# A change to a kernel

A Trainium2 kernel in raw Bass for eight cores. Each change is traced through the code before it is run; then its result is given, and at the end why.

## The inputs

From the reference program:

~~~python
D_MODEL = 1024
BATCH = 8
SEQ = 2048
DEPTH = 1
D_CONF = D_MODEL // 2
D_SC = D_MODEL // 2
GROUP = 128
CONF_KERNEL = 31
SC_KERNEL = 3
N_BRANCH = 2
D_FF = int(math.ceil(8 * D_MODEL / 3 / 256) * 256)
D_IN = 2 * D_CONF + 3 * D_SC + N_BRANCH * D_MODEL
RMS_EPS = 1e-6
LN_EPS = 1e-5
kernel_name = "hybrid_conformer_shortconv_gated_adaln_block"
def setup_inputs(seed: int = 0) -> dict:
    key = jax.random.key(seed)
    ks = jax.random.split(key, 24)
    L, D = DEPTH, D_MODEL
    n = lambda k, shape, s: (jax.random.normal(k, shape, jnp.float32) * s)
    return {
        "x": n(ks[0], (BATCH, SEQ, D), 1.0),
        "c": n(ks[1], (BATCH, D), 1.0),
        "w_ada": n(ks[2], (L, D, 6 * D), 0.3 * D ** -0.5),
        "b_ada": n(ks[3], (L, 6 * D), 0.02),
        "norm1_g": 1.0 + n(ks[4], (L, D), 0.02),
        "w_in": n(ks[5], (L, D, D_IN), D ** -0.5),
        "b_glu": n(ks[6], (L, 2 * D_CONF), 0.02),
        "conf_dw_w": n(ks[7], (L, CONF_KERNEL, D_CONF), CONF_KERNEL ** -0.5),
        "conf_dw_b": n(ks[8], (L, D_CONF), 0.02),
        "conf_ln_g": 1.0 + n(ks[9], (L, D_CONF), 0.02),
        "conf_ln_b": n(ks[10], (L, D_CONF), 0.02),
        "conf_w_out": n(ks[11], (L, D_CONF, D), D_CONF ** -0.5),
        "conf_b_out": n(ks[12], (L, D), 0.02),
        "sc_dw_w": n(ks[13], (L, SC_KERNEL, D_SC), SC_KERNEL ** -0.5),
        "sc_w_out": n(ks[14], (L, D_SC, D), D_SC ** -0.5),
        "b_gate": n(ks[15], (L, N_BRANCH * D), 0.02),
        "w_o": n(ks[16], (L, D, D), D ** -0.5),
        "norm2_g": 1.0 + n(ks[17], (L, D), 0.02),
        "w_gu": n(ks[18], (L, D, 2 * D_FF), D ** -0.5),
        "w_down": n(ks[19], (L, D_FF, D), D_FF ** -0.5),
        "final_g": 1.0 + n(ks[20], (D,), 0.02),
    }
~~~

## The kernel

This version passes the check below. Parts that the changes do not touch are left out, as marked.

~~~python
from contextlib import ExitStack
import numpy as np
import concourse.bass as bass
import concourse.mybir as mybir
from concourse.bass_utils import run_bass_kernel_spmd
F32 = mybir.dt.float32
BF16 = mybir.dt.bfloat16
ALU = mybir.AluOpType
AF = mybir.ActivationFunctionType
ENGS = ("pe", "act", "dve", "pool", "sp")
NCORES = 8
S = 2048
TU = 512
NR = 4
KD = 8
KF = 22
NV = 260
FGROUPS = [(0, 4), (4, 10), (10, 16), (16, 22)]
C_BADA, C_G1, C_BGLU, C_DWB, C_LNG, C_LNB, C_CBO, C_BGATE, C_G2, C_GF, C_DWW, C_SCW, C_EPSR, C_EPSL = (
    0, 48, 56, 64, 68, 72, 76, 84, 100, 108, 116, 244, 256, 257)
class Buf:
    __slots__ = ("name", "w", "r", "lo", "hi", "ov", "excl")
    def __init__(self, name, lo=None, hi=None):
        self.name = name
        self.excl = False
        self.w = None
        self.r = {}
        self.lo = lo
        self.hi = hi
        self.ov = []
class Sched:
    def __init__(self, nc):
        self.nc = nc
        self.ops = {e: [] for e in ENGS}
        self.cnt = {e: 0 for e in ENGS}
        self.known = {e: {} for e in ENGS}
        self.sems = {}
        self.dma_cnt = {}
        self.ibufs = []
    def add_sem(self, key, handle):
        self.sems[key] = handle
    def buf(self, name, lo=None, hi=None):
        b = Buf(name, lo, hi)
        if lo is not None:
            for o in self.ibufs:
                if o.lo < hi and lo < o.hi:
                    o.ov.append(b)
                    b.ov.append(o)
            self.ibufs.append(b)
        return b
    def _need(self, eng, tok):
        if tok is None:
            return
        key, val = tok
        if key == "pe" and eng == "pe":
            return
        if self.known[eng].get(key, 0) >= val:
            return
        self.known[eng][key] = val
        h = self.sems[key]
        self.ops[eng].append(lambda e, h=h, val=val: e.wait_ge(h, val))
# ... lines 62 to 78 left out
    def _mark(self, tok, reads, writes):
        for b in reads:
            if b.r.get(tok[0], 0) < tok[1]:
                b.r[tok[0]] = tok[1]
        for b in writes:
            b.w = tok
            b.r = {}
    def op(self, eng, fn, reads=(), writes=()):
        self.deps(eng, reads, writes)
        self.cnt[eng] += 1
        tok = (eng, self.cnt[eng])
        h = self.sems[eng]
        self.ops[eng].append(lambda e, fn=fn, h=h: fn(e).then_inc(h, 1))
        self._mark(tok, reads, writes)
    def pe_group(self, fns, reads=(), writes=()):
        self.deps("pe", reads, writes)
        self.cnt["pe"] += 1
        tok = ("pe", self.cnt["pe"])
        h = self.sems["pe"]
        for f in fns[:-1]:
            self.ops["pe"].append(lambda e, f=f: f(e))
        self.ops["pe"].append(lambda e, f=fns[-1], h=h: f(e).then_inc(h, 1))
        self._mark(tok, reads, writes)
    def dma(self, eng, semkey, fn, reads=(), writes=()):
        self.deps(eng, reads, writes)
        self.dma_cnt[semkey] = self.dma_cnt.get(semkey, 0) + 16
        tok = (semkey, self.dma_cnt[semkey])
        h = self.sems[semkey]
        self.ops[eng].append(lambda e, fn=fn, h=h: fn(e).then_inc(h, 16))
        self._mark(tok, reads, writes)
        return tok
    def dma_group(self, eng, semkey, fns, reads=(), writes=()):
        self.deps(eng, reads, writes)
        h = self.sems[semkey]
        for fn in fns:
            self.dma_cnt[semkey] = self.dma_cnt.get(semkey, 0) + 16
            self.ops[eng].append(lambda e, fn=fn, h=h: fn(e).then_inc(h, 16))
        tok = (semkey, self.dma_cnt[semkey])
        self._mark(tok, reads, writes)
        return tok
    def wait_tok(self, eng, tok):
        self._need(eng, tok)
    def emit(self):
        with self.nc.Block() as block:
            @block.tensor
            def _(e):
                for f in self.ops["pe"]:
                    f(e)
            @block.scalar
            def _(e):
                for f in self.ops["act"]:
                    f(e)
            @block.vector
            def _(e):
                for f in self.ops["dve"]:
                    f(e)
            @block.gpsimd
            def _(e):
                for f in self.ops["pool"]:
                    f(e)
            @block.sync
            def _(e):
                for f in self.ops["sp"]:
                    f(e)
def build_nc():
    nc = bass.Bass("TRN2", target_bir_lowering=False)
    din = lambda n, s: nc.dram_tensor(n, s, F32, kind="ExternalInput").ap()
    xc_d = din("xc", [NR, 128, KD * TU])
    cb_d = din("cb", [128, 1024])
    wada_d = din("wada", [128, 48 * 1024])
# ... lines 149 to 153 left out
    out_d = nc.dram_tensor("outT", [1024, S], F32, kind="ExternalOutput").ap()
    with ExitStack() as st:
        NARENA = 53200
        arena = st.enter_context(nc.sbuf_tensor("arena", [128, NARENA], F32))
        ps = st.enter_context(nc.psum_tensor("ps", [128, 8 * TU], F32))
        sch = Sched(nc)
        for e in ENGS:
            sch.add_sem(e, st.enter_context(nc.semaphore("s_" + e)))
        def dsem(name):
            sch.add_sem(name, st.enter_context(nc.semaphore(name)))
            return name
        def f32ap(off, n):
            assert off % 4 == 0 and off + 4 * n <= NARENA * 4, (off, n)
            return arena[:, off // 4: off // 4 + n]
        def bfap(off, n):
            assert off % 4 == 0 and n % 2 == 0 and off + 2 * n <= NARENA * 4, (off, n)
            return arena[:, off // 4: off // 4 + n // 2].bitcast(BF16)
        O_XS, O_H, O_VEC, O_CST, O_MOD, O_GM, O_BP = 0, 65536, 98304, 99344, 100176, 100368, 100432
        M = 100480
# ... lines 173 to 180 left out
        B_xs = [[sch.buf("xs%d_%d" % (k, r), O_XS + (r * KD + k) * 2048, O_XS + (r * KD + k + 1) * 2048)
                 for r in range(NR)] for k in range(KD)]
        B_xq = [[sch.buf("xq%d_%d" % (k, q), O_XS + (3 * KD + k) * 2048 + q * 1024, O_XS + (3 * KD + k) * 2048 + q * 1024 + 1024)
                 for q in range(2)] for k in range(KD)]
        B_h = [[sch.buf("h%d_%d" % (k, r), O_H + (k * S + r * TU) * 2, O_H + (k * S + (r + 1) * TU) * 2)
                for r in range(NR)] for k in range(KD)]
        B_vec = sch.buf("vecs", O_VEC, O_VEC + NV * 4)
        B_cst = sch.buf("cst", O_CST, O_CST + 832)
# ... lines 189 to 191 left out
        def mbuf(name, off, nbytes):
            return sch.buf(name, M + off, M + off + nbytes)
        SLOT_OFF = {"A": 0, "B": 8192, "C": 65536, "D": 73728, "CWO": 97536, "SWO": 49280, "E": 49280, "F": 41088}
# ... lines 195 to 197 left out
        def xbuf(name, off, nbytes):
            return sch.buf(name, off, off + nbytes)
        UW, XW = 32 + S, 520
        O_U, O_X, O_ST, O_S = 0, 16640, 33280, 64768
        upad = bfap(O_U, 4 * UW)
        B_upad0 = [xbuf("upad%d" % j, O_U + j * UW * 2, 64) for j in range(4)]
        B_u = [[xbuf("u%d_%d" % (j, r), O_U + (j * UW + 32 + r * TU) * 2, TU * 2) for r in range(NR)] for j in range(4)]
        xsh = bfap(O_X, 16 * XW)
        B_xsh = xbuf("xsh", O_X, 16 * XW * 2)
        stap = bfap(O_ST, 128 * 32)
        B_stap = xbuf("stap", O_ST, 128 * 64)
        sbuf_s = bfap(M + O_S, 4 * S)
        B_s = [[mbuf("s%d_%d" % (j, r), O_S + (j * S + r * TU) * 2, TU * 2) for r in range(NR)] for j in range(4)]
        O_C32, O_CBF, O_CSQ, O_MEAN, O_SQV2, O_RSTD2 = 41472, 49664, 53760, 57856, 59904, 61952
        O_T1, O_SIG = 57472, 97536
# ... lines 213 to 226 left out
        orow = f32ap(O_CSQ, 128)[0:1, :]; B_orow = xbuf("orow", O_CSQ, 512)
        srow = f32ap(O_CBF, TU); B_srow = xbuf("srow", O_CBF, 2048)
        sel = f32ap(M + O_SMALL, 2); B_sel = mbuf("sel", O_SMALL, 8)
        shb = bfap(O_C32, 32 * KD); B_shb = xbuf("shb", O_C32, 64 * KD)
        bgl = f32ap(M + O_SMALL + 32, 8); B_bgl = mbuf("bgl", O_SMALL + 32, 32)
        O_RAW = ([O_H + 7 * 4096 + 2048] + [O_ST + i * 2048 for i in range(4)] + [O_CSQ + i * 2048 for i in range(5)] +
# ... lines 233 to 235 left out
        XST_OFF = [M + 16384, M + 32768, O_X, M + O_S]
        xst = [f32ap(o, KD * TU) for o in XST_OFF]
        B_xst = [[xbuf("xst%d_%d" % (r, k), XST_OFF[r] + k * 2048, 2048) for k in range(KD)] for r in range(NR)]
        sq1 = [bfap(O_C32 + i * 1024, TU) for i in range(8)]; B_sq1 = [xbuf("sq1_%d" % i, O_C32 + i * 1024, 1024) for i in range(8)]
        rs1 = [f32ap(M + O_RS1 + i * 2048, TU) for i in range(2)]; B_rs1 = [mbuf("rs1_%d" % i, O_RS1 + i * 2048, 2048) for i in range(2)]
        class NT:
            pass
        def norm_temps(base, sqbase, tag):
            t = NT()
            sqo = [o + i * 1024 for o in sqbase for i in range(8)]
            t.sq = [bfap(M + o, TU) for o in sqo]
            t.B_sq = [mbuf(tag + "sq%d" % i, o, 1024) for i, o in enumerate(sqo)]
            t.rstd = [f32ap(M + base + i * 2048, TU) for i in range(2)]
            t.B_rstd = [mbuf(tag + "rstd%d" % i, base + i * 2048, 2048) for i in range(2)]
            t.tmp = [f32ap(M + base + 4096 + i * 2048, TU) for i in range(2)]
            t.B_tmp = [mbuf(tag + "tmp%d" % i, base + 4096 + i * 2048, 2048) for i in range(2)]
            return t
        NT_N = norm_temps(94208, (86016, 102400), "n")
        NOT = 8
        ot_i = {"i": 0}
        otile_sem = [dsem("d_ot%d" % i) for i in range(NOT)]
        NT_F = norm_temps(94208, (86016, 102400), "f")
# ... lines 258 to 261 left out
        O_CVP, O_GCS, O_ACC, O_V = 16384, 32896, 36992, 81152
        CW = 2 + S
        cvp = [f32ap(M + O_CVP + i * 8256, CW) for i in range(2)]
        B_cvp0 = [mbuf("cvp0_%d" % i, O_CVP + i * 8256, 8) for i in range(2)]
        B_cvp = [[mbuf("cvp%d_%d" % (i, r), O_CVP + i * 8256 + (2 + r * TU) * 4, TU * 4) for r in range(NR)] for i in range(2)]
        gcs = [f32ap(M + O_GCS + i * 2048, TU) for i in range(2)]; B_gcs = [mbuf("gcs%d" % i, O_GCS + i * 2048, 2048) for i in range(2)]
        acc = [f32ap(M + O_ACC + i * 2048, TU) for i in range(2)]; B_acc = [mbuf("acc%d" % i, O_ACC + i * 2048, 2048) for i in range(2)]
        vbuf = bfap(M + O_V, 4 * S)
        B_v = [[mbuf("v%d_%d" % (j, r), O_V + (j * S + r * TU) * 2, TU * 2) for r in range(NR)] for j in range(4)]
        O_MIX, O_GSB, O_GY = 16384, 57472, 105728
        mixed = bfap(M + O_MIX, KD * S)
        B_mix = [[mbuf("mix%d_%d" % (m, r), O_MIX + (m * S + r * TU) * 2, TU * 2) for r in range(NR)] for m in range(KD)]
        gsb = [f32ap(M + O_GSB + i * 2048, TU) for i in range(2)]; B_gsb = [mbuf("gsb%d" % i, O_GSB + i * 2048, 2048) for i in range(2)]
        gy = [f32ap(M + O_GY + i * 2048, TU) for i in range(2)]; B_gy = [mbuf("gy%d" % i, O_GY + i * 2048, 2048) for i in range(2)]
        O_AB, O_SG = 16384, 81920
        abuf = [bfap(M + O_AB + g * 6 * 4096, 6 * S) for g in range(2)]
        B_ab = [[[mbuf("ab%d_%d_%d" % (g, jj, r), O_AB + g * 24576 + (jj * S + r * TU) * 2, TU * 2) for r in range(NR)]
                 for jj in range(6)] for g in range(2)]
        sg = [f32ap(M + O_SG + i * 2048, TU) for i in range(2)]; B_sg = [mbuf("sg%d" % i, O_SG + i * 2048, 2048) for i in range(2)]
        bank = [ps[:, b * TU:(b + 1) * TU] for b in range(8)]
        B_bank = [sch.buf("bank%d" % b) for b in range(8)]
# ... lines 283 to 285 left out
        def next_bank():
            b = ring["i"] % 6
            ring["i"] += 1
            return b
        def R(r):
            return slice(r * TU, (r + 1) * TU)
        def vcol(c):
            return vecs[:, c:c + 1]
        def ACT(out, in_, func, reads, writes, bias=None, scale=None):
            kw = {}
            if bias is not None:
                kw["bias"] = bias
            if scale is not None:
                kw["scale"] = scale
            sch.op("act", lambda e: e.activation(out=out, in_=in_, func=func, **kw), reads=reads, writes=writes)
        def TT(out, in0, in1, op, reads, writes, eng="dve"):
            sch.op(eng, lambda e: e.tensor_tensor(out=out, in0=in0, in1=in1, op=op), reads=reads, writes=writes)
        def STT(out, in0, scalar, in1, op0, op1, reads, writes, accum_out=None):
            if accum_out is None:
                sch.op("dve", lambda e: e.scalar_tensor_tensor(out=out, in0=in0, scalar=scalar, in1=in1, op0=op0, op1=op1),
                       reads=reads, writes=writes)
            else:
                sch.op("dve", lambda e: e.scalar_tensor_tensor(out=out, in0=in0, scalar=scalar, in1=in1, op0=op0, op1=op1,
                                                               accum_out=accum_out), reads=reads, writes=writes)
        def TS(out, in0, scalar1, op0, reads, writes):
            sch.op("dve", lambda e: e.tensor_scalar(out=out, in0=in0, scalar1=scalar1, scalar2=None, op0=op0),
                   reads=reads, writes=writes)
        def MM(b, pairs, reads):
            fns = []
            n = len(pairs)
            for i, (lt, rh) in enumerate(pairs):
                fns.append(lambda e, lt=lt, rh=rh, i=i: e.matmul(bank[b], lhsT=lt, rhs=rh, start=(i == 0), stop=(i == n - 1)))
            sch.pe_group(fns, reads=reads, writes=[B_bank[b]])
        def load_slot(slot, src, ncols=4096):
            dst = slot_ap[slot][:, 0:ncols]
            return sch.dma("pool", slot_sem[slot], lambda e: e.dma_start(out=dst, in_=src), writes=[slot_buf[slot]])
        s_vec, s_cst, s_cb = dsem("d_vec"), dsem("d_cst"), dsem("d_cb")
        s_x = [[dsem("d_x%d_%d" % (r, q)) for q in range(2)] for r in range(NR)]
        s_w8h = [[dsem("d_w8h%d_%d" % (i, q)) for q in range(2)] for i in range(3)]
        B_slh = [[mbuf("slh%d_%d" % (i, q), SLOT_OFF["ABE"[i]] + q * 4096, 4096) for q in range(2)] for i in range(3)]
        outT3 = out_d.rearrange("(k p) t -> p k t", p=128)
        def load_x(r, q):
            h = 4 * TU
            return sch.dma("sp", s_x[r][q], lambda e: e.dma_start(out=xst[r][:, q * h:(q + 1) * h], in_=xc_d[r][:, q * h:(q + 1) * h]),
                           writes=[B_xst[r][k] for k in range(q * 4, q * 4 + 4)])
        def load_half(i, q):
            dst = slot_ap["ABE"[i]][:, q * 2048:(q + 1) * 2048]
            return sch.dma("pool", s_w8h[i][q], lambda e: e.dma_start(out=dst, in_=w8_d[i][:, q * 2048:(q + 1) * 2048]),
                           writes=[B_slh[i][q]])
        sch.op("dve", lambda e: e.memset(orow, 1.0), writes=[B_orow])
        for u in range(2):
            for hh in range(2):
                sch.op("dve", lambda e, u=u, hh=hh: e.memset(sel[64 * hh:64 * hh + 64, u:u + 1], 1.0 / 32.0 if u == hh else 0.0), writes=[B_sel])
        sch.dma("sp", s_cb, lambda e: e.dma_start(out=crow, in_=cb_d[0:1, :]), writes=[B_crow])
        sch.dma("sp", s_vec, lambda e: e.dma_start(out=vecs, in_=vecs_d), writes=[B_vec])
# ... lines 341 to 343 left out
        def build_stap():
            o3 = stap.rearrange("p (q c) -> p q c", c=32)
            wj = vecs[:, C_DWW:C_DWW + 128]
            i3 = bass.AP(ident32.tensor, ident32.offset, [list(ident32.ap[0]), [0, 128], [1, 32]])
            w3 = bass.AP(wj.tensor, wj.offset, [list(wj.ap[0]), [1, 128], [0, 32]])
            sch.op("dve", lambda e: e.tensor_tensor(out=o3, in0=i3, in1=w3, op=ALU.mult),
                   reads=[B_cst, B_vec], writes=[B_stap])
        s_xsh = dsem("d_xsh")
        def load_xsh(r):
            fns = []
            for i in range(4):
                for p in range(4):
                    c0 = 24 + r * TU - 8 * p
                    dst = xsh[32 * p:32 * p + 32, :].rearrange("p (j c) -> p j c", j=4)[:, :, i * XW:(i + 1) * XW]
                    src = upad[32 * i:32 * i + 32, :].rearrange("p (j c) -> p j c", j=4)[:, :, c0:c0 + XW]
                    fns.append(lambda e, dst=dst, src=src: e.dma_start(out=dst, in_=src))
            return sch.dma_group("sp", s_xsh, fns, reads=[B_u[j][r] for j in range(4)] +
                          [(B_u[j][r - 1] if r > 0 else B_upad0[j]) for j in range(4)], writes=[B_xsh])
        for q in range(2):
            MM(q, [(orow, crow[:, q * 512:(q + 1) * 512])], [B_orow, B_crow])
            ACT(cact[:, q * 512:(q + 1) * 512], bank[q], AF.Silu, [B_bank[q]], [B_cact])
        sch.op("dve", lambda e: e.memset(mod, 0.0), writes=[B_mod])
        STT(bp1, vecs[:, C_BADA + 8:C_BADA + 16], 1.0, vecs[:, C_G1:C_G1 + 8], ALU.add, ALU.mult, [B_vec], [B_bp1])
        def ada_finish(lo, hi):
            TT(mod[:, lo:hi], mod[:, lo:hi], vecs[:, C_BADA + lo:C_BADA + hi], ALU.add, [B_mod, B_vec], [B_mod])
# ... lines 369 to 371 left out
        def crit_load(n):
            i = n % KD
            return sch.dma("sp", wada_sem[i], lambda e: e.dma_start(out=wada[i], in_=wada_d[:, n * 1024:(n + 1) * 1024]), writes=[B_wada[i]])
        def crit_scale(k):
            STT(wada[k], wada[k], 1.0, cact, ALU.mult, ALU.mult, [B_wada[k], B_cact], [B_wada[k], B_sc[k]], accum_out=mod[:, 8 + k:9 + k])
            STT(gm[:, k:k + 1], mod[:, 8 + k:9 + k], vecs[:, C_G1 + k:C_G1 + k + 1], bp1[:, k:k + 1], ALU.mult, ALU.add,
                [B_sc[k], B_bp1, B_vec], [B_gmc[k]])
        def crit_shift(k):
            STT(wada[k], wada[k], 1.0, cact, ALU.mult, ALU.mult, [B_wada[k], B_cact], [B_wada[k], B_sh[k]], accum_out=mod[:, k:k + 1])
            TT(mod[:, k:k + 1], mod[:, k:k + 1], vecs[:, C_BADA + k:C_BADA + k + 1], ALU.add, [B_sh[k], B_vec], [B_sh[k]])
        def in_sq(r, dve=()):
            for k in range(KD):
                xk = xst[r][:, k * TU:(k + 1) * TU]
                if k in dve:
                    TT(sq1[k], xk, xk, ALU.mult, [B_xst[r][k]], [B_sq1[k]])
                else:
                    ACT(sq1[k], xk, AF.Square, [B_xst[r][k]], [B_sq1[k]])
        def in_red(r, b):
            fns = [lambda e, k=k: e.matmul(bank[b], lhsT=ones_d, rhs=sq1[k], start=(k == 0), stop=(k == KD - 1))
                   for k in range(KD)]
            sch.pe_group(fns, reads=list(B_sq1) + [B_cst], writes=[B_bank[b]])
            ACT(rs1[r % 2], bank[b], AF.Ln, [B_bank[b], B_vec], [B_rs1[r % 2]], bias=vcol(C_EPSR))
            ACT(rs1[r % 2], rs1[r % 2], AF.Exp, [B_rs1[r % 2]], [B_rs1[r % 2]], scale=-0.5)
        def in_tmp(r, k):
            xk = xst[r][:, k * TU:(k + 1) * TU]
            TT(xk, xk, rs1[r % 2], ALU.mult, [B_xst[r][k], B_rs1[r % 2]], [B_xst[r][k]])
        def in_hs(r, k):
            out = hbuf[:, k * S + r * TU: k * S + (r + 1) * TU]
            ACT(out, xst[r][:, k * TU:(k + 1) * TU], AF.Copy, [B_xst[r][k], B_gmc[k]], [B_h[k][r]], scale=gm[:, k:k + 1])
        def in_h(r, k, eng):
            xk = xst[r][:, k * TU:(k + 1) * TU]
            out = hbuf[:, k * S + r * TU: k * S + (r + 1) * TU]
            if eng == "act":
                ACT(out, xk, AF.Identity, [B_xst[r][k], B_gmc[k], B_sh[k]], [B_h[k][r]],
                    bias=mod[:, k:k + 1], scale=gm[:, k:k + 1])
            else:
                sch.op(eng, lambda e: e.tensor_scalar(out=out, in0=xk, scalar1=gm[:, k:k + 1], scalar2=mod[:, k:k + 1],
                                                      op0=ALU.mult, op1=ALU.add),
                       reads=[B_xst[r][k], B_gmc[k], B_sh[k]], writes=[B_h[k][r]])
        def xpiece(k, p):
            r, c0, n = p
            return xs[:, (r * KD + k) * TU + c0:(r * KD + k) * TU + c0 + n], (B_xs[k][r] if n == TU else B_xq[k][c0 // 256])
        def norm_apply(p, pi, k, mode, last=False):
# ... lines 415 to 418 left out
            if mode == "final":
# ... lines 420 to 422 left out
                if last and k in (1, 5):
                    TT(ot, xk, rstd, ALU.mult, [B_x, B_rstd], [B_ot[o]], eng="pool")
                    ACT(ot, ot, AF.Copy, [B_ot[o], B_vec], [B_ot[o]], scale=vcol(C_GF + k))
                else:
                    STT(ot, xk, vcol(C_GF + k), rstd, ALU.mult, ALU.mult, [B_x, B_rstd, B_vec], [B_ot[o]])
# ... lines 428 to 441 left out
        def norm_pipe(pieces, order, unit, mode, filler=None, pops=1, lag=2):
            t = NT_F if mode == "final" else NT_N
            G = 4 if mode == "final" else 2
# ... lines 445 to 450 left out
            def slot(m, pi, f32=False):
                s = (pi % 2) * 8 + m
                return (t.sq32 if f32 else t.sq)[s][:, 0:pieces[pi][2]], t.B_sq[s]
            def alone(m, pi):
                return m in ends[pi] and (m == 0 or m - 1 in ends[pi])
            def head(m, pi):
                while m > 0 and m - 1 not in ends[pi]:
                    m -= 1
                return m
            def sq(m, pi):
                xk, B_x = xpiece(m, pieces[pi])
                s, B_s = slot(m, pi, wide and not alone(m, pi))
                ACT(s, xk, AF.Square, [B_x], [B_s])
                if m == 0 or m - 1 in ends[pi]:
                    if m in ends[pi]:
                        reds.append((m, pi))
                else:
                    adds.append((m, pi))
            def add_tiles():
                while adds:
                    m, pi = adds.pop(0)
                    (s0, B0), (s1, B1) = slot(m - 1, pi, wide), slot(m, pi, wide)
                    if m in ends[pi]:
                        o, B_o = slot(head(m, pi), pi) if wide else (s1, B1)
                        TT(o, s0, s1, ALU.add, [B0, B1], [B_o])
                        reds.append((m, pi))
                    else:
                        TT(s1, s0, s1, ALU.add, [B0, B1], [B1])
# ... lines 479 to 482 left out
                nred[pi] += 1
                sch.pe_group([lambda e: e.matmul(bank[b][:, 0:n], lhsT=ones_d, rhs=s, start=first, stop=last)],
                             reads=[B_s, B_cst], writes=[B_bank[b]])
                if last:
                    rs, B_rs = t.rstd[pi % 2][:, 0:n], t.B_rstd[pi % 2]
                    ACT(rs, bank[b][:, 0:n], AF.Ln, [B_bank[b], B_vec], [B_rs], bias=vcol(C_EPSR))
                    ACT(rs, rs, AF.Exp, [B_rs], [B_rs], scale=-0.5)
                    for k in range(KD):
                        tasks.append(lambda k=k: norm_apply(pieces[pi], pi, k, mode, last=(pi == len(pieces) - 1)))
            def pop(n):
                for _ in range(n):
                    if tasks:
                        tasks.pop(0)()
            due = []
            def step(i):
                while due and due[0][0] <= i:
                    red(*due.pop(0)[1])
            def collect(i, d):
                while reds:
                    due.append((i + d, reds.pop(0)))
            i = 0
            for (m, pi) in order:
                unit(m, pieces[pi])
                step(i)
                d = lag if pieces[pi][2] == TU else lag + 1
                add_tiles()
                collect(i, max(1, d - 1) if G > 1 else d)
                sq(m, pi)
                collect(i, d)
                pop(pops)
                i += 1
            if filler is not None:
                state = {"u": 0}
                def after():
                    state["u"] += 1
                    add_tiles()
                    collect(0, 0)
                    if state["u"] == 2:
                        step(10 ** 9)
                    pop(2)
                filler(after)
            add_tiles()
            collect(0, 0)
            step(10 ** 9)
            pop(len(tasks))
        def stages():
            def hk(k, r):
                return hbuf[:, k * S + r * TU: k * S + (r + 1) * TU]
            def w8pairs(slot, blk, r):
                return [(slot_ap[slot][:, kt * 512 + blk * 128: kt * 512 + (blk + 1) * 128], hk(kt, r)) for kt in range(KD)]
            def w8h_unit(i, blk, r):
                c0 = (blk // 2) * 2048 + (blk % 2) * 128
                return ([(slot_ap["ABE"[i]][:, c0 + kt * 256: c0 + kt * 256 + 128], hk(kt, r)) for kt in range(KD)],
                        h_reads(r) + [B_slh[i][blk // 2]])
            def h_reads(r):
                return [B_h[k][r] for k in range(KD)]
            load_x(1, 0)
            load_x(1, 1)
            tok_sc = [crit_load(8 + k) for k in range(KD)]
            tok_sh = [None] * KD
            sch.wait_tok("pool", (s_x[0][0], 16))
            load_half(0, 0)
            load_half(0, 1)
            for jj in range(4):
                sch.op("pool", lambda e, jj=jj: e.memset(upad[:, jj * UW: jj * UW + 32], 0.0), writes=[B_upad0[jj]])
            sch.wait_tok("pool", tok_sc[5])
            load_half(1, 0)
            load_half(1, 1)
            in_sq(0, dve=(1, 3, 5, 7))
            in_red(0, 7)
            for k in range(KD):
                in_tmp(0, k)
            in_sq(1, dve=(5, 7))
            in_red(1, 7)
            lag = {2: (0,), 3: (1, 2), 4: (3, 4), 5: (5,), 6: (6,), 7: (7,)}
            def stream(k, r):
                for blk in range(4):
                    lt = slot_ap["A"][:, k * 512 + blk * 128: k * 512 + (blk + 1) * 128]
                    b = r * 4 + blk
                    sch.pe_group([lambda e, b=b, lt=lt: e.matmul(bank[b], lhsT=lt, rhs=hk(k, r), start=(k == 0), stop=(k == KD - 1))],
                                 reads=[B_h[k][r], B_slh[0][k // 4]], writes=[B_bank[b]])
            for k in range(KD):
                crit_scale(k)
                tok_sh[k] = crit_load(k)
                if k == 1:
                    for kk in range(4):
                        in_tmp(1, kk)
                elif k == 2:
                    for kk in range(4, KD):
                        in_tmp(1, kk)
                in_hs(0, k)
                stream(k, 0)
                for kk in lag.get(k, ()):
                    in_hs(1, kk)
                    stream(kk, 1)
            gl = {"i": 0}
            def raw_out(j, r, q, b):
                n = r * 8 + j * 2 + q
                if n % 4 == 1:
                    sch.op("dve", lambda e: e.tensor_copy(out=raw[n], in_=bank[b]), reads=[B_bank[b]], writes=[B_raw[n]])
                else:
                    ACT(raw[n], bank[b], AF.Copy, [B_bank[b]], [B_raw[n]])
            def u_raw(j, r):
                for q in range(2):
                    b = next_bank()
                    MM(b, *w8h_unit(1, (j % 2) * 2 + q, r))
                    raw_out(j, r, q, b)
            def glu_raw(j, r):
                i = gl["i"] % 2
                gl["i"] += 1
                n = r * 8 + j * 2
                ACT(sig[i], raw[n], AF.Sigmoid, [B_raw[n], B_bgl], [B_sig[i]], bias=bgl[:, 4 + j:5 + j])
                STT(upad[:, j * UW + 32 + r * TU: j * UW + 32 + (r + 1) * TU], raw[n + 1], bgl[:, j:j + 1], sig[i], ALU.add, ALU.mult,
                    [B_raw[n + 1], B_sig[i], B_bgl], [B_u[j][r]])
            def shift_rows():
                w0 = slot_ap["A"].rearrange("p (k c) -> p k c", c=512)
                w1 = slot_ap["B"].rearrange("p (q k c) -> p k q c", q=2, c=256)
                fns = []
                for kk in range(4):
                    for g in range(4):
                        k = (g % 2) * 4 + kk
                        rhs = w0[:, k] if g < 2 else w1[:, k]
                        fns.append(lambda e, g=g, k=k, kk=kk, rhs=rhs: e.matmul(
                            bank[6][32 * g:32 * g + 32, :], lhsT=shb[:, k * 32:(k + 1) * 32], rhs=rhs, start=(kk == 0), stop=(kk == 3)))
                sch.pe_group(fns, reads=[B_shb] + B_slh[0] + B_slh[1], writes=[B_bank[6]])
                ACT(srow, bank[6], AF.Copy, [B_bank[6]], [B_srow])
            def shift_cols():
                sch.pe_group([lambda e, n=n: e.matmul(bank[7][:, 2 * n:2 * n + 2], lhsT=srow[:, n * 128:(n + 1) * 128], rhs=sel,
                                                      start=True, stop=True) for n in range(4)],
                             reads=[B_srow, B_sel], writes=[B_bank[7]])
                cols = bank[7][:, 0:8].rearrange("p (j q u) -> p q u j", q=2, u=2)
                for q, c0 in ((1, 0), (0, 4)):
                    o3, v3 = [a[:, c:c + 4].rearrange("p (u j) -> p u j", u=2) for a, c in ((bgl, c0), (vecs, C_BGLU + c0))]
                    TT(o3, cols[:, q], v3, ALU.add, [B_bank[7], B_vec], [B_bgl])
            crit_shift(0)
            crit_shift(1)
            for r in range(2):
                for blk in range(4):
                    raw_out(blk // 2, r, blk % 2, r * 4 + blk)
            sch.wait_tok("pool", tok_sh[3])
            tok_e = load_half(2, 0)
            load_half(2, 1)
            crit_shift(2)
            crit_shift(3)
            u_raw(2, 0)
            crit_shift(4)
            u_raw(3, 0)
            for k in range(4):
                in_h(0, k, "act")
            crit_shift(5)
            u_raw(2, 1)
            in_h(0, 4, "act")
            in_h(0, 5, "act")
            crit_shift(6)
            in_h(0, 6, "act")
            u_raw(3, 1)
            crit_shift(7)
            m8 = mod[:, 0:KD]
            mrep = bass.AP(m8.tensor, m8.offset, [list(m8.ap[0]), [1, KD], [0, 32]])
            sch.op("dve", lambda e: e.tensor_copy(out=shb.rearrange("p (k c) -> p k c", c=32), in_=mrep), reads=list(B_sh), writes=[B_shb])
            in_h(0, 7, "act")
            for k in range(KD):
                in_h(1, k, ("act", "dve", "act", "act", "dve", "act", "dve", "act")[k])
            load_slot("F", w8_d[3])
            sch.wait_tok("sp", tok_e)
            load_x(2, 0)
            load_x(2, 1)
            sch.wait_tok("sp", (slot_sem["F"], sch.dma_cnt[slot_sem["F"]]))
            load_x(3, 0)
            load_x(3, 1)
            shift_rows()
            def glu(j, r, b1, b2):
                i = gl["i"] % 2
                gl["i"] += 1
                ACT(sig[i], bank[b1], AF.Sigmoid, [B_bank[b1], B_vec], [B_sig[i]], bias=vcol(C_BGLU + 4 + j))
                STT(upad[:, j * UW + 32 + r * TU: j * UW + 32 + (r + 1) * TU], bank[b2], vcol(C_BGLU + j), sig[i], ALU.add, ALU.mult,
                    [B_bank[b2], B_sig[i], B_vec], [B_u[j][r]])
            def u_unit(j, r):
                blk = (j % 2) * 2
                b1 = next_bank()
                b2 = next_bank()
                for (b, bk) in ((b1, blk), (b2, blk + 1)):
                    if j < 2:
                        MM(b, w8pairs("A", bk, r), h_reads(r) + [B_slh[0][0], B_slh[0][1]])
                    else:
                        MM(b, *w8h_unit(1, bk, r))
                glu(j, r, b1, b2)
            def conv_a(r, hook=None):
                for j in range(4):
                    b = next_bank()
                    fns = []
                    for m in range(8):
                        for i in range(4):
                            g = j * 4 + i
                            fns.append(lambda e, b=b, g=g, i=i, m=m: e.matmul(
                                bank[b][32 * i:32 * i + 32, :], lhsT=stap[:, (g * 8 + m) * 32:(g * 8 + m + 1) * 32],
                                rhs=xsh[:, g * XW + 8 - m: g * XW + 8 - m + TU], start=(m == 0), stop=(m == 7)))
                    sch.pe_group(fns, reads=[B_stap, B_xsh], writes=[B_bank[b]])
                    ACT(c32[:, j * TU:(j + 1) * TU], bank[b], AF.Identity, [B_bank[b], B_vec], [B_c32[j]], bias=vcol(C_DWB + j))
                    ACT(csq[:, j * TU:(j + 1) * TU], bank[b], AF.Square, [B_bank[b], B_vec], [B_csq[j]], bias=vcol(C_DWB + j))
                    if j % 2 == 1:
                        TT(cbf[:, j * TU:(j + 1) * TU], c32[:, (j - 1) * TU:j * TU], c32[:, j * TU:(j + 1) * TU], ALU.add,
                           [B_c32[j - 1], B_c32[j]], [B_cbf[j]])
                        TT(csq[:, j * TU:(j + 1) * TU], csq[:, (j - 1) * TU:j * TU], csq[:, j * TU:(j + 1) * TU], ALU.add,
                           [B_csq[j - 1], B_csq[j]], [B_csq[j]])
                    if hook is not None:
                        hook(j)
                if r + 1 < NR:
                    return load_xsh(r + 1)
            pend = []
            def step():
                if pend:
                    pend.pop(0)()
            def flush():
                while pend:
                    step()
            def conv_b(r):
                def st_a():
                    for (bb, src, B_src) in ((6, cbf, B_cbf), (7, csq, B_csq)):
                        MM(bb, [(ones_c, src[:, j * TU:(j + 1) * TU]) for j in (1, 3)], [B_src[1], B_src[3], B_cst])
                    ACT(mean_sb, bank[6], AF.Identity, [B_bank[6]], [B_mean])
                    STT(sqv2, mean_sb, -1.0, mean_sb, ALU.mult, ALU.mult, [B_mean], [B_sqv2])
                    TT(sqv2, bank[7], sqv2, ALU.add, [B_bank[7], B_sqv2], [B_sqv2])
                def st_b():
                    ACT(sqv2, sqv2, AF.Ln, [B_sqv2, B_vec], [B_sqv2], bias=vcol(C_EPSL))
                    ACT(rstd2, sqv2, AF.Exp, [B_sqv2], [B_rstd2], scale=-0.5)
                def st_j(j):
                    i = j % 2
                    TT(t1[i], c32[:, j * TU:(j + 1) * TU], mean_sb, ALU.subtract, [B_c32[j], B_mean], [B_t1[i]])
                    TT(t1[i], t1[i], rstd2, ALU.mult, [B_t1[i], B_rstd2], [B_t1[i]])
                    ACT(sbuf_s[:, j * S + r * TU: j * S + (r + 1) * TU], t1[i], AF.Silu, [B_t1[i], B_vec], [B_s[j][r]],
                        bias=vcol(C_LNB + j), scale=vcol(C_LNG + j))
                pend.append(st_a)
                pend.append(st_b)
                for j in range(4):
                    pend.append(lambda j=j: st_j(j))
            O_BG = 32768
            NRG = 4
            cactG = f32ap(O_BG, 1024); B_cactG = xbuf("cactG", O_BG, 4096)
            junkG = [f32ap(O_BG + 4096 + i * 4096, 1024) for i in range(2)]
            B_junkG = [xbuf("junkG%d" % i, O_BG + 4096 + i * 4096, 4096) for i in range(2)]
            ringG = [f32ap(O_BG + 12288 + i * 4096, 1024) for i in range(NRG)]
            B_ringG = [xbuf("ringG%d" % i, O_BG + 12288 + i * 4096, 4096) for i in range(NRG)]
            ringG_sem = [dsem("d_ringG%d" % i) for i in range(NRG)]
            B_modc = {n: sch.buf("modc%d" % n, O_MOD + n * 4, O_MOD + n * 4 + 4) for n in range(16, 48)}
            s_cG = dsem("d_cactG")
            bg = {"dma": 0, "n": 0}
            def bg_dma():
                c = bg["dma"]
                if c >= 32:
                    return
                bg["dma"] += 1
                i, n = c % NRG, 16 + c
                sch.dma("sp", ringG_sem[i], lambda e: e.dma_start(out=ringG[i], in_=wada_d[:, n * 1024:(n + 1) * 1024]),
                        writes=[B_ringG[i]])
            def bg_init():
                sch.dma("sp", s_cG, lambda e: e.dma_start(out=cactG, in_=cb_d), writes=[B_cactG])
                for _ in range(NRG):
                    bg_dma()
            def bg_step():
                c = bg["n"]
                if c >= 32:
                    return
                bg["n"] += 1
                i, n = c % NRG, 16 + c
                if c == 0:
                    ACT(cactG, cactG, AF.Silu, [B_cactG], [B_cactG])
                STT(junkG[c % 2], ringG[i], 1.0, cactG, ALU.mult, ALU.mult, [B_ringG[i], B_cactG], [B_junkG[c % 2], B_modc[n]],
                    accum_out=mod[:, n:n + 1])
                bg_dma()
                if c == 7:
                    ada_finish(16, 24)
                elif c == 31:
                    ada_finish(24, 48)
                    sch.op("dve", lambda e: e.scalar_tensor_tensor(out=gm[:, 8:16], in0=mod[:, 32:40], scalar=1.0,
                                                                   in1=vecs[:, C_G2:C_G2 + 8], op0=ALU.add, op1=ALU.mult),
                           reads=[B_mod, B_vec], writes=[B_gm])
            sc_slots = ["E", "F", "A"]
            sc = {"i": 0}
            def sc_mm(b, unit, r):
                if unit[0] == "E":
                    MM(b, *w8h_unit(2, unit[1], r))
                else:
                    MM(b, w8pairs(unit[0], unit[1], r), h_reads(r) + [slot_buf[unit[0]]])
            def sc_unit(j, r, hooks=(None, None)):
                if r == 0:
                    sch.op("pool", lambda e, j=j: e.memset(cvp[j % 2][:, 0:2], 0.0), writes=[B_cvp0[j % 2]])
                cv = cvp[j % 2]
                units = []
                for q in range(3):
                    seq = j * 3 + q
                    units.append((sc_slots[seq // 4], seq % 4))
                i = sc["i"] % 2
                sc["i"] += 1
                b = next_bank()
                sc_mm(b, units[0], r)
                ACT(gcs[i], bank[b], AF.Identity, [B_bank[b]], [B_gcs[i]])
                if hooks[0] is not None:
                    hooks[0]()
                b = next_bank()
                sc_mm(b, units[1], r)
                TT(cv[:, 2 + r * TU: 2 + (r + 1) * TU], bank[b], gcs[i], ALU.mult, [B_bank[b], B_gcs[i]], [B_cvp[j % 2][r]])
                rd = [B_cvp[j % 2][r]] + ([B_cvp[j % 2][r - 1]] if r > 0 else [B_cvp0[j % 2]])
                ACT(acc[i], cv[:, r * TU + 2: r * TU + 2 + TU], AF.Identity, rd + [B_vec], [B_acc[i]], scale=vcol(C_SCW + j * 3 + 2))
                step()
                STT(acc[i], cv[:, r * TU + 1: r * TU + 1 + TU], vcol(C_SCW + j * 3 + 1), acc[i], ALU.mult, ALU.add,
                    rd + [B_vec, B_acc[i]], [B_acc[i]])
                STT(acc[i], cv[:, r * TU: r * TU + TU], vcol(C_SCW + j * 3), acc[i], ALU.mult, ALU.add,
                    rd + [B_vec, B_acc[i]], [B_acc[i]])
                if hooks[1] is not None:
                    hooks[1]()
                b = next_bank()
                sc_mm(b, units[2], r)
                TT(vbuf[:, j * S + r * TU: j * S + (r + 1) * TU], bank[b], acc[i], ALU.mult, [B_bank[b], B_acc[i]], [B_v[j][r]])
                step()
            def in_apply(r, ks=range(KD)):
                for k in ks:
                    in_tmp(r, k)
                    in_h(r, k, "pool" if k in (1, 4) else "act")
            sc_unit(0, 0, (shift_cols, None))
            glu_raw(0, 0)
            sc_unit(0, 1)
            in_sq(2, dve=(7,))
            glu_raw(1, 0)
            def hook2():
                in_red(2, 6)
                in_apply(2)
            sc_unit(1, 0, (None, hook2))
            glu_raw(2, 0)
            glu_raw(3, 0)
            sc_unit(1, 1)
            for j in range(4):
                glu_raw(j, 1)
            load_xsh(0)
            build_stap()
            u_unit(0, 2)
            in_sq(3)
            u_unit(1, 2)
            u_unit(2, 2)
            in_red(3, 7)
            in_apply(3)
            u_unit(3, 2)
            conv_a(0)
            conv_b(0)
            for j in range(4):
                u_unit(j, 3)
                step()
                if j == 1:
                    load_slot("A", w8_d[4])
            load_slot("B", w8_d[5])
            flush()
            sc_unit(0, 2)
            sc_unit(0, 3)
            conv_a(1)
            conv_b(1)
            sc_unit(1, 2)
            sc_unit(1, 3)
            load_slot("SWO", w4_d[1])
            sc_unit(2, 0)
            flush()
            conv_a(2)
            conv_b(2)
            for r in range(1, NR):
                sc_unit(2, r)
            flush()
            load_slot("CWO", w4_d[0])
            conv_a(3)
            conv_b(3)
            for r in range(NR):
                sc_unit(3, r)
            flush()
            bg_init()
            load_slot("A", w8_d[6])
            def reload_x(r):
                sch.dma("sp", s_xr[r], lambda e: e.dma_start(out=xs[:, r * 4096:(r + 1) * 4096], in_=xc_d[r]),
                        writes=[B_xs[k][r] for k in range(KD)])
            gate_slots = ["B", "A", "B", "A"]
            for m in range(KD):
                gi = m // 2
                slot = gate_slots[gi]
                blkA, blkB = (m % 2) * 2, (m % 2) * 2 + 1
                for r in range(NR):
                    b = next_bank()
                    MM(b, w8pairs(slot, blkA, r), h_reads(r) + [slot_buf[slot]])
                    ACT(gsb[0], bank[b], AF.Sigmoid, [B_bank[b], B_vec], [B_gsb[0]], bias=vcol(C_BGATE + m))
                    b = next_bank()
                    MM(b, [(slot_ap["CWO"][:, kt * 1024 + m * 128: kt * 1024 + (m + 1) * 128], sbuf_s[:, kt * S + r * TU: kt * S + (r + 1) * TU])
                           for kt in range(4)], [B_s[kt][r] for kt in range(4)] + [slot_buf["CWO"]])
                    i = r % 2
                    STT(gy[i], bank[b], vcol(C_CBO + m), gsb[0], ALU.add, ALU.mult, [B_bank[b], B_gsb[0], B_vec], [B_gy[i]])
                    b = next_bank()
                    MM(b, w8pairs(slot, blkB, r), h_reads(r) + [slot_buf[slot]])
                    ACT(gsb[1], bank[b], AF.Sigmoid, [B_bank[b], B_vec], [B_gsb[1]], bias=vcol(C_BGATE + 8 + m))
                    b = next_bank()
                    MM(b, [(slot_ap["SWO"][:, kt * 1024 + m * 128: kt * 1024 + (m + 1) * 128], vbuf[:, kt * S + r * TU: kt * S + (r + 1) * TU])
                           for kt in range(4)], [B_v[kt][r] for kt in range(4)] + [slot_buf["SWO"]])
                    TT(gsb[1], bank[b], gsb[1], ALU.mult, [B_bank[b], B_gsb[1]], [B_gsb[1]])
                    TT(mixed[:, m * S + r * TU: m * S + (r + 1) * TU], gsb[1], gy[i], ALU.add, [B_gsb[1], B_gy[i]], [B_mix[m][r]])
                    if m > 0 or r > 0:
                        bg_step()
                    if m == KD - 1 and r == 0:
                        bg_step()
                if m in (1, 2):
                    reload_x(m - 1)
                if m == 1:
                    load_slot("B", w8_d[7])
                if m == 3:
                    load_slot("A", w8_d[8])
                if m == 5:
                    load_slot("B", w8_d[9])
            assert bg["n"] == 32
            reload_x(2)
            reload_x(3)
            load_slot("A", w8_d[10])
            load_slot("C", w8_d[11])
            load_slot("D", w8_d[12])
            def wo_unit(m, p):
                r = p[0]
                slot = "B" if m < 4 else "A"
                b = next_bank()
                MM(b, [(slot_ap[slot][:, kt * 512 + (m % 4) * 128: kt * 512 + (m % 4 + 1) * 128],
                        mixed[:, kt * S + r * TU: kt * S + (r + 1) * TU]) for kt in range(KD)],
                   [B_mix[kt][r] for kt in range(KD)] + [slot_buf[slot]])
                xk, B_x = xpiece(m, p)
                STT(xk, bank[b], mod[:, 16 + m:17 + m], xk, ALU.mult, ALU.add, [B_bank[b], B_mod, B_x], [B_x])
            ffn_slots = ["C", "D", "B", "A"]
            fs = {"i": 0, "next_gu": 13, "next_wd": 0}
            gu_slot = {}
            gu_done = set()
            fcnt = {"i": 0}
            def gu_unit(g, j, r):
                j0, j1 = FGROUPS[g]
                q = j // 2
                if q not in gu_slot:
                    slot = ffn_slots[fs["i"] % 4]
                    fs["i"] += 1
                    if q >= 2:
                        load_slot(slot, w8_d[11 + q])
                    gu_slot[q] = slot
                slot = gu_slot[q]
                blk = (j % 2) * 2
                i = fcnt["i"] % 2
                fcnt["i"] += 1
                b = next_bank()
                MM(b, w8pairs(slot, blk, r), h_reads(r) + [slot_buf[slot]])
                ACT(sg[i], bank[b], AF.Silu, [B_bank[b]], [B_sg[i]])
                b = next_bank()
                MM(b, w8pairs(slot, blk + 1, r), h_reads(r) + [slot_buf[slot]])
                jj = j - j0
                TT(abuf[g % 2][:, jj * S + r * TU: jj * S + (r + 1) * TU], bank[b], sg[i], ALU.mult,
                   [B_bank[b], B_sg[i]], [B_ab[g % 2][jj][r]])
                gu_done.add((j, r))
            def fill(after):
                for (j, rr) in [(0, 0), (1, 0), (0, 1), (1, 1), (2, 0), (3, 0), (2, 1), (3, 1), (0, 2), (1, 2)]:
                    gu_unit(0, j, rr)
                    after()
            full = [(r, 0, TU) for r in range(NR)]
            wo_order = ([(m, 0) for m in range(4)] + [(m, 1) for m in range(4)] + [(m, 0) for m in range(4, KD)] +
                        [(m, 1) for m in range(4, KD)] + [(m, r) for r in (2, 3) for m in range(KD)])
            norm_pipe(full, wo_order, wo_unit, 2, filler=fill)
            def gu_stage(g):
                j0, j1 = FGROUPS[g]
                if g == 0:
                    order = [(j, r) for r in range(NR) for j in (0, 1)] + [(j, r) for j in range(2, j1) for r in range(NR)]
                else:
                    order = [(j, r) for j in range(j0, j1) for r in range(NR)]
                for (j, r) in order:
                    if (j, r) not in gu_done:
                        gu_unit(g, j, r)
            def wd_slot(g, half):
                slot = ffn_slots[fs["i"] % 4]
                fs["i"] += 1
                load_slot(slot, wd_d[g * 2 + half], ncols=3072)
                return slot
# ... lines 957 to 972 left out
            def down_stage(g):
                parts = [(g, [wd_slot(g, 0), wd_slot(g, 1)])]
                for m in range(KD):
                    for r in range(NR):
                        down_unit(parts, m, (r, 0, TU))
            def down_last():
                s = [wd_slot(g, half) for half in range(2) for g in (2, 3)]
                parts = [(2, [s[0], s[2]]), (3, [s[1], s[3]])]
                pieces = [(r, 0, TU) for r in range(NR - 1)] + [(NR - 1, 0, 256), (NR - 1, 256, 256)]
                norm_pipe(pieces, [(m, pi) for pi in range(len(pieces)) for m in range(KD)],
                          lambda m, p: down_unit(parts, m, p), "final", lag=2)
# ... lines 984 to 989 left out
            down_last()
        s_xr = [dsem("d_xr%d" % r) for r in range(NR)]
        stages()
        for i in range(NOT):
# ... lines 994 to 997 left out
def _chunk(v):
    return np.ascontiguousarray(np.asarray(v, np.float32).reshape(-1, 128).T)
def _unit(W, col_starts, kpad=None):
    KT = W.shape[0] // 128
    Wr = W.reshape(KT, 128, W.shape[1])
    U = np.concatenate([Wr[:, :, c:c + 128] for c in col_starts], axis=2)
    U = U.transpose(1, 0, 2)
    if kpad is not None and kpad > KT:
        U = np.concatenate([U, np.zeros((128, kpad - KT, U.shape[2]), np.float32)], axis=1)
    return np.ascontiguousarray(U).reshape(128, -1)
_NC_CACHE = {}
def _prep(x, c, w_ada, b_ada, norm1_g, w_in, b_glu, conf_dw_w, conf_dw_b, conf_ln_g, conf_ln_b, conf_w_out,
# ... lines 1010 to 1032 left out
    cst[:, 0:32] = np.tile(np.eye(32, dtype=np.float32), (4, 1))
# ... lines 1034 to 1067 left out
    for b in (range(NCORES) if cores is None else cores):
        in_maps.append({
            "xc": np.ascontiguousarray(x[b].reshape(NR, TU, KD, 128).transpose(0, 3, 2, 1)).reshape(NR, 128, KD * TU),
            "cb": np.ascontiguousarray(np.broadcast_to(c[b][None, :], (128, 1024))),
            "wada": wada, "vecs": vecs, "cst": cst, "w8": w8, "w4": w4, "wd": wd,
        })
    return in_maps
def kernel(**inputs):
    in_maps = _prep(**inputs)
    if "nc" not in _NC_CACHE:
        _NC_CACHE["nc"] = build_nc()
    nc = _NC_CACHE["nc"]
    res = run_bass_kernel_spmd(nc, in_maps, core_ids=list(range(NCORES)))
    out = np.stack([np.ascontiguousarray(res.results[b]["outT"].T) for b in range(NCORES)], axis=0)
    return out.astype(np.float32)
~~~

## The check

Each version is built for the chip and then run in the instruction-level simulator with its race detector on. The run must end, and the outputs must be finite and agree with the reference within bounds. A version can fail by a data race, a semaphore race, a deadlock, NaN or inf, wrong values, a read of memory that it has not written, or a refusal by the build. The simulator fills memory that was never written with NaN and refuses most reads of bytes that still belong to an earlier tile.

## Change 1, to the kernel above

~~~diff
--- before.py
+++ after.py
@@ -605,7 +605,7 @@
                         fns.append(lambda e, g=g, k=k, kk=kk, rhs=rhs: e.matmul(
                             bank[6][32 * g:32 * g + 32, :], lhsT=shb[:, k * 32:(k + 1) * 32], rhs=rhs, start=(kk == 0), stop=(kk == 3)))
                 sch.pe_group(fns, reads=[B_shb] + B_slh[0] + B_slh[1], writes=[B_bank[6]])
-                ACT(srow, bank[6], AF.Copy, [B_bank[6]], [B_srow])
+                sch.op("dve", lambda e: e.tensor_copy(out=srow, in_=bank[6]), reads=[B_bank[6]], writes=[B_srow])
             def shift_cols():
                 sch.pe_group([lambda e, n=n: e.matmul(bank[7][:, 2 * n:2 * n + 2], lhsT=srow[:, n * 128:(n + 1) * 128], rhs=sel,
                                                       start=True, stop=True) for n in range(4)],
@@ -640,6 +640,7 @@
             m8 = mod[:, 0:KD]
             mrep = bass.AP(m8.tensor, m8.offset, [list(m8.ap[0]), [1, KD], [0, 32]])
             sch.op("dve", lambda e: e.tensor_copy(out=shb.rearrange("p (k c) -> p k c", c=32), in_=mrep), reads=list(B_sh), writes=[B_shb])
+            shift_rows()
             in_h(0, 7, "act")
             for k in range(KD):
                 in_h(1, k, ("act", "dve", "act", "act", "dve", "act", "dve", "act")[k])
@@ -650,7 +651,6 @@
             sch.wait_tok("sp", (slot_sem["F"], sch.dma_cnt[slot_sem["F"]]))
             load_x(3, 0)
             load_x(3, 1)
-            shift_rows()
             def glu(j, r, b1, b2):
                 i = gl["i"] % 2
                 gl["i"] += 1
@@ -802,7 +802,7 @@
             sc_unit(0, 0, (shift_cols, None))
             glu_raw(0, 0)
             sc_unit(0, 1)
-            in_sq(2, dve=(7,))
+            in_sq(2, dve=(3, 7))
             glu_raw(1, 0)
             def hook2():
                 in_red(2, 6)
@@ -811,12 +811,11 @@
             glu_raw(2, 0)
             glu_raw(3, 0)
             sc_unit(1, 1)
-            for j in range(4):
-                glu_raw(j, 1)
+            glu_raw(0, 1)
             load_xsh(0)
             build_stap()
             u_unit(0, 2)
-            in_sq(3)
+            in_sq(3, dve=(1, 3, 5, 7))
             u_unit(1, 2)
             u_unit(2, 2)
             in_red(3, 7)
@@ -826,6 +825,8 @@
             conv_b(0)
             for j in range(4):
                 u_unit(j, 3)
+                if j < 3:
+                    glu_raw(j + 1, 1)
                 step()
                 if j == 1:
                     load_slot("A", w8_d[4])
~~~

### Trace

1. The diff, in order.
   - `shift_rows`: the copy from `bank[6]` to `srow` moves from ACT to a DVE `tensor_copy`.
   - The `shift_rows()` call moves up to just after the write of `shb`, ahead of `in_h(0, 7)`, `in_h(1, k)`, the F load and `load_x(2..3)`.
   - `in_sq(2)`: k=3 joins k=7 on DVE.
   - The loop `glu_raw(j, 1)` for j=0..3 shrinks to `glu_raw(0, 1)`.
   - `in_sq(3)`: k=1,3,5,7 go to DVE.
   - In the `u_unit(j, 3)` loop, `glu_raw(j + 1, 1)` is added for j=0,1,2. It touches raw 10..15, `sig`, and `B_u[1..3][1]`.

2. DVE copy of `bank[6]`. Is the operand legal? Source and destination are both fp32 with 512 columns. The Trainium skill's PSUM page lets VectorE read PSUM. The op reads `B_bank[6]` and writes `B_srow`, so the group token and the later `shift_cols` read stay tracked. The change of engine is sound.

3. Earlier `shift_rows`. Are its inputs ready? `shb` is written on the preceding line, and slots A and B were loaded by `load_half`. Bank 6 last held stream block r=1, blk=2; `raw_out(1, 1, 0, 6)` read it earlier, and the PE group waits on that reader through `writes=[B_bank[6]]`. The `u_raw` units use `ring["i"] % 6`, so they never reach bank 6. `srow` covers 49664..51712, `sq1` ends at 49664, and the visible raw block starts at 53760. `shb` overlaps `sq1_0`, but `in_sq(2)` comes later in the code and the overlap list covers it. Nothing fails here.

4. The squares on DVE. `TT(sq1[k], xk, xk, ...)` is the existing branch, with both inputs at the same start partition. Each input is read under `B_xst[r][k]` and written under `B_sq1[k]`, and `in_red` waits on all eight. The arithmetic is the same.

5. Who writes each u tile before each `load_xsh`? `load_xsh(r)` reads `B_u[j][r]` for j=0..3, plus r-1 or the pad.
   - `load_xsh(0)`: the r=0 tiles come from `glu_raw(0..3, 0)`, all earlier in the code. Its columns start at c0=24 and end at 544, which is exactly the end of r=0. This load is complete.
   - `load_xsh(1)`: it is issued inside `conv_a(0)` by `if r + 1 < NR: return load_xsh(r + 1)`. For p=0, c0 = 24+512 = 536 and the end is 1056, so it copies `upad` columns 536..1055 of every j, the r=1 columns 544..1055 among them.

6. At that point, which r=1 tiles exist? The order is now `glu_raw(0, 1)`, `load_xsh(0)`, `build_stap`, `u_unit(0..3, 2)`, `conv_a(0)`, and only then the loop with `glu_raw(1, 1)` after `u_unit(0, 3)`, `glu_raw(2, 1)` after `u_unit(1, 3)`, and `glu_raw(3, 1)` after `u_unit(2, 3)`. So `B_u[0][1]` is written and `B_u[1..3][1]` are not.

7. Could the tracking hold the DMA back? A wait comes only from tokens already recorded, and the three producers are recorded after it. They get a wait on the DMA's read instead, so the order is enforced the wrong way round. That makes no race: the load certainly takes old bytes. No later `load_xsh(1)` exists; `conv_a(1)` consumes this `xsh`, with 3 of 4 channel blocks bad. `load_xsh(2)` comes after `conv_a(1)` and finds all r=1 tiles written.

8. What bytes are taken? `u1_1` sits at (2080+32+512)*2 = 5248, `u2_1` at 9408 and `u3_1` at 13568. The printed early writers of 0..16640 are the 64-byte pad memsets. The places of `wada`, `cact`, `crow` and raw 10..15 are on left-out lines. If nothing was placed there, the bytes are the simulator's NaN fill. If fp32 data was placed there, its low halves read as bf16 have arbitrary exponents, NaN and enormous values among them. Only leftover bf16 data would be tame.

9. Propagation: `conv_a(1)` multiplies these by `stap`, squares them into `csq`, and the layer norm sums over all channels. One NaN or inf therefore reaches every channel of that token and then the output.

10. Does deferring the raws add a fault? Raw 10..15 must outlive `conv_a(0)`, `build_stap` and `in_apply(3)`. Their offsets are left out, so this remains open and is not needed.

11. Weighing: the moved copy, the early shift and the squares hold up. The certain fault on every schedule is `load_xsh(1)` ahead of `glu_raw(1..3, 1)`. The waits are satisfiable, so the run should proceed, with NaN or inf the likeliest sign. Finite wrong values, or a report of unwritten memory, come next.

Verdict before the run: it produces NaN or inf (chance of passing: 3 in 100).

### Result

The version read memory that it had not written, or went out of bounds.

~~~text
RuntimeError: Attempt to read data for sbuf tensor arena (id: 6) accessed memory that's partially uninitialized
~~~

## Trying a fix

Steps 5 to 7 found it, and step 8 named the bytes: `arena` is where `upad` lies, and `load_xsh(1)` reads `u1_1`, `u2_1` and `u3_1` before their `glu_raw`. "Partially uninitialized" fits a source only partly written; the message prints no offset.

~~~diff
--- before.py
+++ after.py
@@ -815,4 +815,6 @@
             load_xsh(0)
             build_stap()
+            for j in range(1, 4):
+                glu_raw(j, 1)
             u_unit(0, 2)
             in_sq(3, dve=(1, 3, 5, 7))
@@ -826,6 +828,4 @@
             for j in range(4):
                 u_unit(j, 3)
-                if j < 3:
-                    glu_raw(j + 1, 1)
                 step()
                 if j == 1:
~~~

All four r=1 tiles now precede `conv_a(0)`, so `load_xsh(1)` waits for them. `load_xsh(0)` and `build_stap` stay ahead of the three calls, and the first load ends at column 544, before r=1. Raw 10..15 need survive only those two; their left-out offsets likely avoid `xsh` and `stap`. Calling them before `u_unit(0, 2)` avoids longer raw lifetimes. A fault hidden in the moved shift or the DVE squares is the remaining risk, and a small one. Chance of passing: 89 in 100.

The patched version passed the check.

The run confirms that the three `glu_raw(j, 1)` calls ahead of `conv_a(0)` close the fault, and that the moved shift and the DVE squares pass beside them; the patched version was not run on a chip.

It is a cure. It gives up spreading those calls among `u_unit(j, 3)`, but keeps `load_xsh(0)` and `build_stap` ahead of them. The `hook` of `conv_a` might be another place, untested; raw 10..15 would then have to outlive `in_apply(3)` and what `conv_a(0)` has written, which left-out lines decide. That raw 10..15 miss `xsh` and `stap` was a guess at left-out lines; the pass supports it, because both are written before the three calls read those tiles.

## Why change 1 failed

The rule, no read of unwritten bytes, comes from the check and the message. That the order was wrong comes from the code: `_need` can wait only for recorded tokens. The original kernel was protected by `for j in range(4): glu_raw(j, 1)` ahead of `conv_a(0)`.

A chip would be harmed (not run): `conv_a(1)` would convolve stale bytes for three of the four j blocks.

The trace in hindsight. The cause was right, but the forecast put NaN or inf first and a report of unwritten memory only next. Steps 5 to 7 decided it.

Step 3: "the visible raw block starts at 53760" is false. Visible raw tiles also lie at 33280..41472, from `O_ST`, and at 96256..98304, in `O_H`; they still miss `srow`.

Step 5: "Its columns start at c0=24" holds only for p=0. For p=1, 2 and 3 they start at 16, 8 and 0, inside the 32-column pad, so that load is still complete.

Step 8: "the printed early writers of 0..16640 are the 64-byte pad memsets" omits `glu_raw(j, 0)`, `glu_raw(0, 1)` and `u_unit(j, 2)`, though none writes r=1 of j=1..3.

Step 11: "the run should proceed" is false; the read was refused.

The result settles step 8's doubt about the fill: some bytes were unwritten. Step 10 stays open for `in_apply(3)` and `conv_a(0)`, because the patched version reads raw 10..15 before both; it reads them after `build_stap` and passes. Step 9's spread was not run.

To carry over. When producers are moved later in a scheduler that waits only on tokens already recorded, find every reader, including a prefetch issued at the end of a helper such as `conv_a`. Check that each source tile's writer is appended before it.
